# A change to a kernel

A Trainium2 kernel in raw Bass for eight cores. Each change is traced through the code before it is run; then its result is given, and at the end why.

## The inputs

From the reference program:

~~~python
D_MODEL = 1024
BATCH = 8
SEQ = 2048
DEPTH = 2
DEC_BATCH = 128
DEC_SEQ = 1
PAST_LEN = 16384
PAGE_SIZE = 128
N_MIXERS = 2
N_LAYERS_A = (DEPTH + 1) // 2
N_LAYERS_B = DEPTH // 2
D_FF = 2816
CONV_A_WIDTH = 31
CONV_B_WIDTH = 3
RMS_EPS = 1e-6
LN_EPS = 1e-5
FFN_RES_WEIGHT = 0.5
kernel_name = "hybrid_conformer_shortconv_decoder_step"
def setup_inputs(seed: int = 0) -> dict:
    key = jax.random.key(seed)
    ks = iter(jax.random.split(key, 32))
    f32 = jnp.float32
    D = D_MODEL
    def nrm(shape, scale):
        return jax.random.normal(next(ks), shape, f32) * scale
    def gain(shape):
        return 1.0 + 0.02 * jax.random.normal(next(ks), shape, f32)
    return {
        "x_prompt": nrm((BATCH, SEQ, D), 1.0),
        "x_sample": nrm((DEC_BATCH, DEC_SEQ, D), 1.0),
        "state_conv_a": nrm((N_LAYERS_A, DEC_BATCH, CONV_A_WIDTH - 1, D), 1.0),
        "state_conv_b": nrm((N_LAYERS_B, DEC_BATCH, CONV_B_WIDTH - 1, D), 1.0),
        "ffn1_norm": gain((DEPTH, D)),
        "ffn1_w_gate": nrm((DEPTH, D, D_FF), D ** -0.5),
        "ffn1_w_up": nrm((DEPTH, D, D_FF), D ** -0.5),
        "ffn1_w_down": nrm((DEPTH, D_FF, D), D_FF ** -0.5),
        "mix_norm": gain((DEPTH, D)),
        "ffn2_norm": gain((DEPTH, D)),
        "ffn2_w_gate": nrm((DEPTH, D, D_FF), D ** -0.5),
        "ffn2_w_up": nrm((DEPTH, D, D_FF), D ** -0.5),
        "ffn2_w_down": nrm((DEPTH, D_FF, D), D_FF ** -0.5),
        "final_norm": gain((D,)),
        "a_w_pw1": nrm((N_LAYERS_A, D, 2 * D), D ** -0.5),
        "a_b_pw1": nrm((N_LAYERS_A, 2 * D), 0.02),
        "a_w_dw": nrm((N_LAYERS_A, CONV_A_WIDTH, D), CONV_A_WIDTH ** -0.5),
        "a_b_dw": nrm((N_LAYERS_A, D), 0.02),
        "a_ln_g": gain((N_LAYERS_A, D)),
        "a_ln_b": nrm((N_LAYERS_A, D), 0.02),
        "a_w_pw2": nrm((N_LAYERS_A, D, D), D ** -0.5),
        "a_b_pw2": nrm((N_LAYERS_A, D), 0.02),
        "b_w_in": nrm((N_LAYERS_B, D, 3 * D), D ** -0.5),
        "b_w_conv": nrm((N_LAYERS_B, CONV_B_WIDTH, D), CONV_B_WIDTH ** -0.5),
        "b_w_out": nrm((N_LAYERS_B, D, D), D ** -0.5),
    }
~~~

## The kernel

This version passes the check below. Parts that the changes do not touch are left out, as marked.

~~~python
import collections
import contextlib
import numpy as np
import concourse.bass as bass
import concourse.mybir as mybir
from concourse.bass_utils import run_bass_kernel_spmd
F32 = mybir.dt.float32
BF16 = mybir.dt.bfloat16
U8 = mybir.dt.uint8
I16 = mybir.dt.int16
U32 = mybir.dt.uint32
AF = mybir.ActivationFunctionType
# ... lines 13 to 15 left out
D = 1024
DFF = 2816
SEQ = 2048
NSAMP = 16
TT = SEQ + NSAMP
KC = 8
CA_W = 31
CB_W = 3
TILES = [(0, 412), (412, 412), (824, 412), (1236, 412), (1648, 416)]
NT = len(TILES)
# ... lines 26 to 28 left out
FFN_GROUPS = [(0, 6), (6, 8), (14, 8)]
# ... lines 30 to 45 left out
NCONST = 416
PH = 4
# ... lines 48 to 55 left out
NSLOT = 6
SLOT_ELEMS = 2048
HB_W = 2080
O_X = 0
O_XN = O_X + KC * TT * 4
O_HB = O_XN + KC * TT * 2
O_WR = O_HB + KC * HB_W * 2
O_CONST = O_WR + NSLOT * SLOT_ELEMS * 2
O_WQP = O_CONST + NCONST * 4
O_MASK = O_WQP + NG * NTAP * 4
O_ONES = O_MASK + 64
O_ST = O_ONES + 256
O_RS = O_ST + 4096
# ... lines 69 to 78 left out
O_CSB = O_TS + 128
O_QS = O_CSB + 512
O_U = O_S
O_T = O_U + 16384
O_SB = O_T + 8192
# ... lines 84 to 91 stand in the diff
NORMAL_ORDER = [(jj, ti) for jj in range(2) for ti in range(NT)]
FIRST_ORDER = [(0, 0), (0, 1), (1, 0), (1, 1), (0, 2), (1, 2), (0, 3), (1, 3), (0, 4), (1, 4)]
FFN_NORM = [0, 2, 3, 5]
FFN_FIRST_UPDATE = [0, 4, 7, 11]
# ... lines 96 to 98 left out
NORM_GAIN = [C_FFN1N[0], C_MIXN[0], C_FFN2N[0], C_FFN1N[1], C_MIXN[1], C_FFN2N[1], C_FINN]
# ... lines 100 to 103 left out
    def __init__(self, by, name, step=1):
        self.by = by
        self.name = name
        self.step = step
        self.value = {}
        self.place = {}
# ... lines 110 to 113 left out
    def up(self, *key):
        self.total += self.step
        self.clock[self.by] = self.clock.get(self.by, 0) + self.step
        assert self.value.setdefault(key, self.total) == self.total, (self.name, key)
        self.place[key] = self.clock[self.by]
        return self.handle, self.step
    def at(self, *key):
        return self, self.value.get(key, self.step), self.place.get(key, self.step)
# ... lines 122 to 124 left out
    def new(self, *marks):
        out = []
        for mark in marks:
            if mark is None:
                continue
            sig, value, place = mark
            if self.covered.get(sig.by, 0) < place:
                self.covered[sig.by] = place
                out.append((sig.handle, value))
        return out
    def must(self, mark):
        sig, value, place = mark
        self.covered[sig.by] = max(self.covered.get(sig.by, 0), place)
        return sig.handle, value
def weight_units():
    def ffn(f):
        for j0, n in FFN_GROUPS:
# ... lines 142 to 150 left out
    for mp in range(4):
# ... lines 152 to 155 left out
        for kind in "chb":
            yield "bin", kind, cp
    for mp in range(4):
        yield "bout", mp
    yield from ffn(3)
UNITS = list(weight_units())
class Order:
# ... lines 163 to 170 stand in the diff
    def use_banks(self, n):
        self.banks = collections.deque(range(n))
    def bank(self):
        b = self.banks.popleft()
        self.banks.append(b)
        return b
# ... lines 177 to 184 left out
    def queue_norm(self, n, ti, rest=0):
        self.later.append((n, ti, -1))
        for _ in range(rest):
# ... lines 188 to 221 left out
        bank = self.stat()
# ... lines 223 to 239 left out
    def pair_done(self, f, j, last):
        yield "refill", (f, "gate", j - j % 2), last
        yield "refill", (f, "up", j - j % 2), last
    def first_group(self):
# ... lines 244 to 257 left out
        for i, (j, ti) in enumerate(order):
# ... lines 259 to 264 left out
            if i in squares:
                tt, c0 = squares[i]
                for c in range(c0, c0 + 4):
                    yield "square", 0, tt, c
            yield from self.pump(8 if i == 15 else 4)
            if i in sums:
# ... lines 271 to 276 stand in the diff
            for m in range(KC):
                yield (kind,) + key + (m, ti, self.bank())
# ... lines 279 to 283 left out
                elif 0 < ti < NT - 1 and m == 2:
                    self.queue_norm(nxt, ti - 1, 2)
# ... lines 286 to 376 stand in the diff
                yield from self.tiled_final_stage("down", FFN_FIRST_UPDATE[f] + gi, (f, gi))
                for mp in range(4):
                    yield "refill", (f, "down", j0, mp), ("down", f, gi, KC - 1, NT - 1)
# ... lines 380 to 388 left out
        elif c in (5, 7):
            yield "z_mean", i0 + (4 if c == 5 else 6)
        elif c in (6, 8):
# ... lines 392 to 395 left out
        elif c in (3, 4, 6, 8):
# ... lines 397 to 418 left out
        update = None
# ... lines 420 to 472 left out
        for ti in range(1, NT):
# ... lines 474 to 491 left out
        for mp in range(4):
# ... lines 493 to 499 left out
        for ti in range(NT):
# ... lines 501 to 528 left out
        for mp in range(4):
# ... lines 530 to 534 left out
    for step in Order().whole():
# ... lines 536 to 540 left out
SLOT, FOLLOWS = ring_slots()
# ... lines 542 to 547 left out
def emit(nc, signals):
    def din(name, shape):
        return nc.dram_tensor(name, list(shape), F32, kind="ExternalInput").ap()
    def dout(name, shape):
        return nc.dram_tensor(name, list(shape), F32, kind="ExternalOutput").ap()
# ... lines 553 to 568 left out
    nap = dout("nap", [D, 30])
    nas = dout("nas", [D, NSAMP * 30])
    nbp = dout("nbp", [D, 2])
    nbs = dout("nbs", [D, NSAMP * 2])
# ... lines 573 to 580 left out
    psum = es.enter_context(nc.psum_tensor("ps", [128, 8, 512], F32))
    def view(off, shape, dt):
        isz = 4 if dt in (F32, U32) else 2
        n = int(np.prod(shape))
        v = arena[:, off:off + n * isz].bitcast(dt)
        if len(shape) == 2:
            return v.rearrange("p (a b) -> p a b", a=shape[0])
        if len(shape) == 3:
            return v.rearrange("p (a b c) -> p a b c", a=shape[0], b=shape[1])
        return v
    X = view(O_X, [KC, TT], F32)
    XN = view(O_XN, [KC, TT], BF16)
    HB = view(O_HB, [KC, HB_W], BF16)
# ... lines 594 to 596 left out
    ST = view(O_ST, [2, 512], F32)
# ... lines 598 to 604 stand in the diff
    ACCB3 = view(O_RS + 3072, [512], BF16)
    ACCB = view(O_ACCB, [512], BF16)
# ... lines 607 to 637 left out
    CBB = XN[:, 0:4, 1536:2048]
    CQ = XN[:, 4:8, 1536:2048]
    MV = view(O_SQ + 4096, [2, 512], F32)
# ... lines 641 to 655 stand in the diff
    def signal(by, name, step=1):
        sig = signals.setdefault(name, Signal(by, name, step))
        sig.bind(es.enter_context(nc.semaphore(name)), clock)
        return sig
# ... lines 660 to 665 left out
    unit_in = [landing("unit_in%d" % s) for s in range(NSLOT)]
# ... lines 667 to 670 left out
    nas_out = landing("nas_out")
    states_out = landing("states_out")
# ... lines 673 to 675 left out
    produced = signal("pe", "produced")
    sevened = signal("pe", "sevened")
    downed = signal("pe", "downed")
    norm_summed = signal("pe", "norm_summed")
# ... lines 680 to 689 left out
    logged = signal("act", "logged")
# ... lines 691 to 696 stand in the diff
    mean_squared = signal("act", "mean_squared")
# ... lines 698 to 700 left out
    tap2_done = signal("act", "tap2_done")
# ... lines 702 to 709 stand in the diff
    taps_cast = signal("dve", "taps_cast")
# ... lines 711 to 724 left out
    weight_summed = signal("pool", "weight_summed")
# ... lines 726 to 728 left out
    def slot_view(u):
        rows = dict(FFN_GROUPS)[u[2]] if len(u) == 4 else KC
        return WR[:, SLOT[u], 0:rows * 256].rearrange("p (a b) -> p a b", a=rows)
# ... lines 732 to 746 left out
        r0, rows = u[2], dict(FFN_GROUPS)[u[2]]
# ... lines 748 to 750 left out
    def x_before(upd, m, ti):
        return updated.at(upd - 1, m, ti) if upd > 0 else x_piece(ti, m)
    def x_of_norm(n, ti, c):
        for upd, after in NORM_AFTER_UPDATE.items():
# ... lines 755 to 758 left out
        t0, w = TILES[ti]
# ... lines 760 to 797 left out
    def tensor(e):
        waits = Waits()
        new, must = waits.new, waits.must
        freed = {}
        def group(b, w, terms, done, onto=False):
            for k, (lhs, rhs, marks) in enumerate(terms):
                early = new(*marks)
                for x in early[:-1]:
                    e.wait_ge(*x)
                mm = e.matmul(psum[:, b, 0:w], lhs, rhs, start=(k == 0 and not onto), stop=(k == len(terms) - 1),
                              skip_group_check=onto)
                for x in early[-1:]:
                    mm._wait_ge(*x)
            if done is not None:
                mm.then_inc(*done)
# ... lines 813 to 817 left out
        def unit_mark(unit, half=1):
            if unit in UNITS[0:2] and half == 0:
                return half_in[UNITS.index(unit)].at(0)
            return unit_in[SLOT[unit]].at(unit)
        for x in new(ones_set.at(0)):
            e.wait_ge(*x)
        for what, *a in Order().whole():
# ... lines 825 to 849 left out
            elif what == "products":
                f, j, ti, bg, bu = a
                w = TILES[ti][1]
                ug, uu = (f, "gate", j - j % 2), (f, "up", j - j % 2)
                group(bg, w, xn_terms(ug, j % 2, FFN_NORM[f], ti, [unit_mark(ug, j % 2), freed.get(bg)]), None)
                group(bu, w, xn_terms(uu, j % 2, FFN_NORM[f], ti, [unit_mark(uu, j % 2), freed.get(bu)]), produced.up(f, j, ti))
# ... lines 856 to 897 stand in the diff
                j0, n = FFN_GROUPS[gi]
                ud = (f, "down", j0, m // 2)
                wv = slot_view(ud)
                first = [freed.get(b), gated.at(f, j0 + n - 2, ti), gated.at(f, j0 + n - 1, ti), unit_mark(ud)]
# ... lines 902 to 999 left out
    def scalar(e):
        waits = Waits()
        new, must = waits.new, waits.must
# ... lines 1003 to 1011 left out
        for what, *a in Order().whole():
# ... lines 1013 to 1077 left out
            elif what == "norm_apply":
# ... lines 1079 to 1084 left out
                if split_norm(n, ti) and c == KC - 1:
# ... lines 1086 to 1088 left out
                    e.dma_start(out=ydst[:, c - 1:c + 1, t0:t0 + w], in_=X[:, c - 1:c + 1, t0:t0 + w]).then_inc(*stored.up("y", ti, c))
            elif what == "gate":
                f, j, ti, bg, bu, s = a
                w = TILES[ti][1]
                for x in new(st_freed[s]):
                    e.wait_ge(*x)
                e.activation(out=ST[:, s, 0:w], in_=psum[:, bg, 0:w], func=AF.Silu)._wait_ge(
# ... lines 1096 to 1116 stand in the diff
            elif what == "pw1":
                c, ti, ba, bg, s = a
# ... lines 1119 to 1121 left out
                e.activation(out=ST[:, s, 0:w], in_=psum[:, bg, 0:w], func=AF.Sigmoid, bias=ccol(C_BPW1 + 8 + c), scale=1.0)._wait_ge(
# ... lines 1123 to 1200 left out
    def vector(e):
        waits = Waits()
        new, must = waits.new, waits.must
# ... lines 1204 to 1206 left out
        for what, *a in Order().whole():
            if what == "in_squares":
                squares_read = in_summed.at(a[0])
            elif what == "norm_apply":
# ... lines 1211 to 1217 left out
                if split_norm(n, ti):
                    both = psum[:, bank[0]:bank[1] + 1:bank[1] - bank[0], 0:w // 2]
                    of_x = X[:, c, t0:t0 + w].rearrange("p (h t) -> p h t", h=2)
                    for h0, h1 in ((0, 1), (1, 2)) if c == 2 else ((0, 2),):
                        done = e.scalar_tensor_tensor(out=of_x[:, h0:h1, :], in0=of_x[:, h0:h1, :], scalar=ccol(NORM_GAIN[n] + c),
                                                      in1=both[:, h0:h1, :], op0=ALU.mult, op1=ALU.mult)._wait_ge(
                            *must(rooted.at("rms", n, ti, h1 - 1)))
                    done.then_inc(*applied.up(n, ti, c))
                    continue
                e.scalar_tensor_tensor(out=dst[:, c, t0:t0 + w], in0=X[:, c, t0:t0 + w], scalar=ccol(NORM_GAIN[n] + c),
                                       in1=root_of(n, ti, bank), op0=ALU.mult, op1=ALU.mult)._wait_ge(
                    *must(rooted.at("rms", n, ti))).then_inc(*applied.up(n, ti, c))
            elif what == "gate":
                f, j, ti, bg, bu, s = a
                t0, w = TILES[ti]
# ... lines 1233 to 1283 stand in the diff
                    *must(silued.at(f, j + m, ti))).then_inc(*gated.up(f, j + m, ti))
            elif what == "down":
                f, gi, m, ti, b = a
                t0, w = TILES[ti]
                upd = FFN_FIRST_UPDATE[f] + gi
                for x in new(x_before(upd, m, ti)):
                    e.wait_ge(*x)
                if split_norm(NORM_AFTER_UPDATE.get(upd), ti) and m == KC - 1:
                    for h, cols in enumerate(halves(ti)):
                        xh = X[:, m, t0 + cols.start:t0 + cols.stop]
                        e.scalar_tensor_tensor(out=xh, in0=psum[:, b, cols], scalar=0.5, in1=xh, op0=ALU.mult, op1=ALU.add)._wait_ge(
# ... lines 1295 to 1430 left out
            elif what == "bout":
# ... lines 1432 to 1435 left out
                e.tensor_tensor(out=X[:, m, t0:t0 + w], in0=psum[:, b, 0:w], in1=X[:, m, t0:t0 + w], op=ALU.add)._wait_ge(
                    *must(bouted.at(m, ti))).then_inc(*updated.up(BOUT_UPDATE, m, ti))
    def gpsimd(e):
        waits = Waits()
        new, must = waits.new, waits.must
        tile_added = None
# ... lines 1442 to 1448 stand in the diff
            e.wait_ge(*x)
        for half in range(2):
            if half:
                load_x(e, 1)
            for v in range(2):
                c0 = half * 128
                e.dma_start(out=slot_view(UNITS[v])[:, :, c0:c0 + 128], in_=unit_source(UNITS[v])[:, :, c0:c0 + 128]).then_inc(
                    *(unit_in[v].up(UNITS[v]) if half else half_in[v].up(0)))
        for ti in range(2, NT):
# ... lines 1458 to 1460 left out
        for what, *a in Order().whole():
# ... lines 1462 to 1484 left out
            elif what == "norm_apply":
                n, ti, c, bank = a
                if on_pool(n, ti, c):
# ... lines 1488 to 1490 left out
                    e.tensor_tensor(out=X[:, c, t0:t0 + w], in0=X[:, c, t0:t0 + w], in1=pool_root(ti),
                                    op=ALU.mult).then_inc(*pool_applied.up(n, ti, c))
# ... lines 1493 to 1495 left out
            elif what == "refill":
                unit, last = a
                if unit in FOLLOWS:
                    for x in new(behind[last[0]].at(*last[1:])):
# ... lines 1500 to 1531 stand in the diff
                for x in new(evicted.at(i), ln_read[r]):
# ... lines 1533 to 1535 left out
                e.tensor_tensor(out=CQ[:, r, :], in0=cslot(i), in1=cslot(i), op=ALU.mult).then_inc(*ln_squared.up(i))
# ... lines 1537 to 1544 left out
        new = waits.new
# ... lines 1546 to 1707 left out
~~~

## The check

Each version is built for the chip and then run in the instruction-level simulator with its race detector on. The run must end, and the outputs must be finite and agree with the reference within bounds. A version can fail by a data race, a semaphore race, a deadlock, NaN or inf, wrong values, a read of memory that it has not written, or a refusal by the build. The simulator fills memory that was never written with NaN and refuses most reads of bytes that still belong to an earlier tile.

## Change 1, to the kernel above

~~~diff
--- before.py
+++ after.py
@@ -84,8 +84,8 @@
 NPAIR = 2
 TW = TILES[0][1]
 O_TSUM = O_S
-O_WSUM = O_TSUM + NPAIR * 3 * 4 * TW * 2
-O_ACCB = max(O_SB + 4096, O_QS + 512, O_WSUM + 12 * 1024)
+O_WSUM = O_TSUM + NPAIR * 4 * 4 * TW * 2
+O_ACCB = max(O_SB + 4096, O_QS + 512, O_WSUM + 4 * 1024)
 ARENA = O_ACCB + 1024
 X_PIECES = [4, 2, 2, 1, 1]
 SUM_AT = 3
@@ -163,8 +163,10 @@
     def __init__(self):
         self.use_banks(6)
         self.next_stat = 0
-        self.next_set = 0
-        self.sum_set = {}
+        self.sums_ahead = collections.deque()
+        self.sum_place = {}
+        self.made = set()
+        self.aside = collections.deque()
         self.next_st = 0
         self.later = collections.deque()
         self.sum_bank = {}
@@ -271,6 +273,9 @@
                 self.queue_norm(0, sums[i])
             if (j, ti) in ((1, 4), (3, 4), (5, 4)):
                 yield from self.pair_done(0, j, ("products", 0, j, ti))
+                yield from self.next_sums()
+        self.h_sums(0, 0, 0)
+        self.h_sums(0, 0, 1)
     def tiled_final_stage(self, kind, upd, key):
         nxt = NORM_AFTER_UPDATE[upd]
         for ti in range(NT):
@@ -286,91 +291,158 @@
                 elif ti == NT - 1 and m == 1:
                     self.queue_norm(nxt, ti - 1, 1)
         self.queue_norm(nxt, NT - 1)
-    def weight_sums(self, f, j):
-        self.sum_set[f, j] = self.next_set
-        self.next_set ^= 1
-        yield "weight_sums", f, j, self.sum_set[f, j]
-    def seven_products(self, f, j, p):
+    def plain_pair(self, f, j):
+        return j < (6 if f == 0 else 2)
+    def start_sums(self, f):
+        assert not self.sums_ahead
+        self.nsum = 0
+        for gi, (j0, n) in enumerate(FFN_GROUPS):
+            for j in range(j0, j0 + n, 2):
+                if not self.plain_pair(f, j):
+                    self.sums_ahead.extend([(f, "gate", j), (f, "up", j)])
+            if gi < len(FFN_GROUPS) - 1:
+                self.sums_ahead.extend((f, "down", j0, mp) for mp in range(4))
+    def next_sums(self):
+        if self.sums_ahead:
+            unit = self.sums_ahead.popleft()
+            self.sum_place[unit] = self.nsum % 3
+            self.nsum += 1
+            yield "weight_sums", unit, self.sum_place[unit], self.nsum == 3
+    def x_sums(self, f, gi, p, which):
+        for i in which:
+            self.aside.append(("x_sum", f, gi, p, i))
+    def h_sums(self, f, gi, p):
+        for i in (3, 1, 2, 4):
+            self.aside.append(("h_sum", f, gi, p, i))
+    def spare(self, n):
+        for _ in range(n):
+            if self.aside:
+                self.made.add(self.aside[0])
+                yield self.aside.popleft()
+    def seven(self, i, unit, banks, gi, p):
+        f = unit[0]
+        if i in (1, 5, 6, 7, 4):
+            kind = "h_sum" if unit[1] == "down" else "x_sum"
+            for need in {5: [1], 6: [2], 7: [3], 4: [4]}.get(i, []):
+                assert (kind, f, 0 if kind == "x_sum" and need in (1, 3) else gi, p, need) in self.made
+        yield "seven", i, unit, banks, gi, p, self.sum_place[unit]
+    def seven_products(self, f, j, p, release=False):
+        gi = sum(j >= j0 for j0, _ in FFN_GROUPS) - 1
         ga, gb, ua, ub, gc, uc = [self.banks.popleft() for _ in range(6)]
         self.banks.extend((gb, ub, ga, gc, ua, uc))
-        g = "gate", (ga, gb, gc)
-        u = "up", (ua, ub, uc)
-        key = f, j, p, self.sum_set[f, j]
-        yield ("seven", 1) + g + key
-        yield ("first_copy",) + g + key
-        yield ("seven", 2) + g + key
-        yield ("sum11",) + g + key
-        yield ("seven", 1) + u + key
-        yield ("first_copy",) + u + key
-        yield ("seven", 2) + u + key
-        yield ("sum11",) + u + key
+        g = "gate", (ga, gb, gc), f, j, p
+        u = "up", (ua, ub, uc), f, j, p
+        ug = (f, "gate", j), (ga, gb, gc), gi, p
+        uu = (f, "up", j), (ua, ub, uc), gi, p
+        key = f, j, p
+        yield from self.seven(1, *ug)
+        yield ("first_copy",) + g
+        yield from self.seven(2, *ug)
+        yield ("sum11",) + g
+        yield from self.seven(1, *uu)
+        yield ("first_copy",) + u
+        yield from self.seven(2, *uu)
+        yield ("sum11",) + u
         yield ("quarter", 0, 0, gb, ub, 0) + key
-        yield ("seven", 6) + g + key
-        yield ("second_copy",) + g + key
-        yield ("seven", 5) + g + key
-        yield ("seven", 6) + u + key
-        yield ("second_copy",) + u + key
-        yield ("seven", 7) + g + key
-        yield ("third_copy",) + g + key
-        yield ("sum22",) + g + key
-        yield ("seven", 5) + u + key
-        yield ("seven", 7) + u + key
-        yield ("third_copy",) + u + key
-        yield ("sum22",) + u + key
+        yield from self.spare(1)
+        yield from self.seven(6, *ug)
+        yield ("second_copy",) + g
+        yield from self.seven(5, *ug)
+        yield from self.seven(6, *uu)
+        yield ("second_copy",) + u
+        yield from self.seven(7, *ug)
+        yield ("third_copy",) + g
+        yield ("sum22",) + g
+        yield from self.seven(5, *uu)
+        yield from self.seven(7, *uu)
+        yield ("third_copy",) + u
+        yield ("sum22",) + u
         yield ("quarter", 1, 1, gb, ub, 1) + key
-        yield ("seven", 4) + g + key
+        yield from self.spare(1)
+        yield from self.seven(4, *ug)
         yield ("quarter_silu", 1, 0, ga, ua, 0) + key
-        yield ("seven", 3) + g + key
-        yield ("sum12",) + g + key
+        yield from self.seven(3, *ug)
+        yield ("sum12",) + g
         yield ("quarter_silu", 0, 1, gc, uc, 1) + key
-        yield ("seven", 4) + u + key
+        if release:
+            yield from self.next_sums()
+        yield from self.seven(4, *uu)
         yield ("quarter_gate", 1, 0, ga, ua, 0) + key
-        yield ("seven", 3) + u + key
-        yield ("sum12",) + u + key
+        yield from self.seven(3, *uu)
+        yield ("sum12",) + u
         yield ("quarter_gate", 0, 1, gc, uc, 1) + key
+        yield from self.spare(1)
+        if release:
+            yield from self.next_sums()
+    def seven_downs(self, f, gi, mp):
+        a0, b0, a1, b1, c0, c1 = [self.banks.popleft() for _ in range(6)]
+        self.banks.extend((b0, b1, c0, a0, c1, a1))
+        banks = (a0, b0, c0), (a1, b1, c1)
+        unit = f, "down", FFN_GROUPS[gi][0], mp
+        last = gi, mp, banks
+        for i, p, after in ((1, 0, "clone"), (1, 1, "clone"), (5, 0, "22c"), (2, 0, "11"), (6, 0, "12a"), (5, 1, "22c"), (2, 1, "11"),
+                            (6, 1, "12a"), (7, 0, "22a"), (3, 0, "12c"), (7, 1, "22a"), (4, 0, "21"), (3, 1, "12c"), (4, 1, "21")):
+            yield from self.seven(i, unit, banks[p], gi, p)
+            yield "down_clone" if after == "clone" else "down_add", unit, gi, mp, p, banks[p], after
+            if mp == 3:
+                if i == 6:
+                    self.x_sums(f, gi + 1, p, (2,))
+                if i == 4:
+                    self.x_sums(f, gi + 1, p, (4,))
+            if (i, p) in ((6, 1), (3, 0), (4, 0), (4, 1)):
+                yield from self.spare(1)
     def ffn(self, f, hold=3):
         rate = 4 if f == 1 else 2
+        self.start_sums(f)
         for gi, (j0, n) in enumerate(FFN_GROUPS):
+            last = gi == len(FFN_GROUPS) - 1
             if f == 0 and gi == 0:
                 yield from self.first_group()
             for j in range(j0, j0 + n, 2):
                 if f == 0 and gi == 0:
                     continue
-                if j + 2 < j0 + n:
-                    yield from self.weight_sums(f, j + 2)
                 if j == 0:
+                    yield from self.next_sums()
+                    yield from self.next_sums()
                     for it, (jj, ti) in enumerate(FIRST_ORDER):
                         item = yield from self.products(f, jj, ti)
                         yield from self.gate(item)
                         yield from self.pump(rate if it < hold else max(rate, 3), hold=it < hold)
-                        if 4 <= it < 8:
-                            yield "column_sum", f, 0, it - 4
+                        if it == 3:
+                            self.x_sums(f, 0, 0, (3, 1, 2, 4))
+                        yield from self.spare(1)
                     yield from self.pair_done(f, j + 1, ("products", f, j + 1, NT - 1))
+                    yield from self.next_sums()
+                    self.x_sums(f, 0, 1, (3, 1, 2, 4))
                     continue
                 yield from self.seven_products(f, j, 0)
                 if j > 2:
-                    yield from self.seven_products(f, j, 1)
+                    if not last and j + 2 == j0 + n:
+                        self.h_sums(f, gi, 0)
+                    yield from self.seven_products(f, j, 1, release=True)
+                    if not last and j + 2 == j0 + n:
+                        self.h_sums(f, gi, 1)
                 for jj in range(2):
                     item = yield from self.products(f, j + jj, NT - 1)
                     yield from self.gate(item)
-                    if j == 2:
-                        yield "column_sum", f, 1, 2 * jj
-                        yield "column_sum", f, 1, 2 * jj + 1
+                    yield from self.spare(3)
                 if j == 2:
-                    yield from self.seven_products(f, j, 1)
-                    yield from self.pair_done(f, j, ("seven", f, j, 1, "up", 3))
+                    yield from self.seven_products(f, j, 1, release=True)
+                    yield from self.pair_done(f, j, ("seven", (f, "up", j), 1, 3))
                 else:
                     yield from self.pair_done(f, j, ("products", f, j + 1, NT - 1))
-            if gi < len(FFN_GROUPS) - 1:
-                for m in range(KC):
-                    if m == 4:
-                        yield from self.weight_sums(f, j0 + n)
-                    for ti in range(NT):
-                        yield "down", f, gi, m, ti, self.bank()
-                    if f == 0 and gi == 0:
-                        yield "column_sum", 0, m // 4, m % 4
-                    if m % 2 == 1:
-                        yield "refill", (f, "down", j0, m // 2), ("down", f, gi, m, NT - 1)
+            if not last:
+                yield from self.spare(8)
+                for mp in range(4):
+                    yield from self.seven_downs(f, gi, mp)
+                    for m in (2 * mp, 2 * mp + 1):
+                        yield "down", f, gi, m, NT - 1, self.bank()
+                        yield from self.spare(1)
+                        if f == 0 and gi == 0 and m < 4:
+                            self.x_sums(0, 0, m // 2, ((3, 1)[m % 2],))
+                    yield from self.next_sums()
+                    yield "refill", (f, "down", j0, mp), ("down", f, gi, 2 * mp + 1, NT - 1)
+                yield from self.spare(8)
             else:
                 if f == 0:
                     yield ("taps_load",)
@@ -598,7 +670,7 @@
     RS = view(O_RS, [2, 512], F32)
     SQ = view(O_SQ, [KC, 512], BF16)
     SQF = view(O_SQ, [4, 512], F32)
-    TSUM = view(O_TSUM, [NPAIR * 3 * 4, TW], BF16)
+    TSUM = view(O_TSUM, [NPAIR * 4 * 4, TW], BF16)
     SQA = view(O_HB + 4 * HB_W * 2, [7, 512], F32)
     SQ0 = view(O_CB, [8, 512], F32)
     ACCB0 = view(O_HB + 4 * HB_W * 2 + 14336, [512], BF16)
@@ -641,15 +713,21 @@
     ID32 = CONST[:, C_ID32:C_ID32 + 32]
     WDW = CONST[:, C_WDW:C_WDW + KC * CA_W].rearrange("p (c k) -> p c k", c=KC)
     WCB = CONST[:, C_WCB:C_WCB + KC * CB_W].rearrange("p (c k) -> p c k", c=KC)
-    def weight_sum(s, kind, i):
-        n = s * 8 + (0 if kind == "gate" else 4) + i
-        return view(O_WQP + n * 1024 if n < 4 else O_WSUM + (n - 4) * 1024, [4, 128], BF16)
-    def column_sum(p, i):
+    def weight_sum(place, i, rows=4):
+        off = (O_WQP, O_WSUM, O_RS)[place] + i * 1024
+        return view(off, [rows, 128], BF16)
+    def pair_of_tiles(p):
+        return [slice(TILES[ti][0], TILES[ti][0] + TW) for ti in (2 * p, 2 * p + 1)]
+    def x_sum(p, i):
         if i == 1:
-            t0, w = TILES[2 * p + 1]
-            return XN[:, 0:4, t0:t0 + w]
-        n = (p * 3 + {2: 0, 3: 1, 4: 2}[i]) * 4
+            return XN[:, 0:4, pair_of_tiles(p)[1]]
+        n = (p * 4 + {3: 0, 2: 1, 4: 2}[i]) * 4
         return TSUM[:, n:n + 4, :]
+    def h_sum(p, i, rows):
+        if i == 1:
+            return HB[:, 0:rows, pair_of_tiles(p)[1]]
+        n = (p * 4 + {2: 1, 4: 2, 3: 3}[i]) * 4
+        return TSUM[:, n:n + rows, :]
     def ccol(c0, n=1):
         return CONST[:, c0:c0 + n]
     clock = {}
@@ -691,6 +769,7 @@
     rooted = signal("act", "rooted")
     silued = signal("act", "silued")
     copied = signal("act", "copied")
+    cloned = signal("act", "cloned")
     sigmoided = signal("act", "sigmoided")
     state_shifted = signal("act", "state_shifted")
     evicted = signal("act", "evicted")
@@ -702,8 +781,10 @@
     ones_set = signal("dve", "ones_set")
     applied = signal("dve", "applied")
     gated = signal("dve", "gated")
-    column_summed = signal("dve", "column_summed")
+    x_summed = signal("dve", "x_summed")
+    h_summed = signal("dve", "h_summed")
     quarter_summed = signal("dve", "quarter_summed")
+    part_added = signal("dve", "part_added")
     last_updated = signal("dve", "last_updated")
     updated = signal("dve", "updated")
     v_zeroed = signal("dve", "v_zeroed")
@@ -856,42 +937,61 @@
                 freed[bg] = silued.at(f, j, ti)
                 freed[bu] = gated.at(f, j, ti)
             elif what == "seven":
-                i, kind, (ba, bb, bc), f, j, p, s = a
-                n0, n1 = (slice(TILES[ti][0], TILES[ti][0] + TW) for ti in (2 * p, 2 * p + 1))
-                wv = slot_view((f, kind, j))
-                q = f, j, p, kind
+                i, unit, (ba, bb, bc), gi, p, place = a
+                f, kind, j = unit[:3]
+                n0, n1 = pair_of_tiles(p)
+                wv = slot_view(unit)
+                if kind == "down":
+                    r = dict(FFN_GROUPS)[j] // 2
+                    of = HB
+                    summed_at = [None] + [h_summed.at(f, gi, p, t) for t in range(1, 5)]
+                    columns = [None] + [h_sum(p, t, r) for t in range(1, 5)]
+                    ready = {2: [cloned.at(unit, p)], 6: [cloned.at(unit, p)], 7: [part_added.at(unit, p, "12a")],
+                             4: [part_added.at(unit, p, "22a")], 3: [part_added.at(unit, p, "22c")]}.get(i, [])
+                else:
+                    r = 4
+                    of = XN
+                    summed_at = [None] + [x_summed.at(f, 0 if t in (1, 3) else gi, p, t) for t in range(1, 5)]
+                    columns = [None] + [x_sum(p, t) for t in range(1, 5)]
+                    q = f, j, p, kind
+                    ready = {6: [copied.at(*q, 1)], 7: [copied.at(*q, 2)], 4: [copied.at(*q, 3)], 3: [quarter_summed.at(*q, 22)]}.get(i, [])
                 if i == 1:
-                    b, left, right = ba, wv[:, 0:4, 0:128], XN[:, 0:4, n0]
-                    marks = [unit_mark((f, kind, j)), freed.get(ba)]
+                    b, left, right = ba, wv[:, 0:r, 0:128], of[:, 0:r, n0]
+                    marks = [unit_mark(unit), freed.get(ba)]
+                    if kind == "down":
+                        n = dict(FFN_GROUPS)[j]
+                        marks += [freed.get(bb), gated.at(f, j + n - 2, 2 * p), gated.at(f, j + n - 1, 2 * p)]
                 elif i == 2:
-                    b, left, right = bb, wv[:, 4:8, 0:128], XN[:, 4:8, n0]
-                    marks = [freed.get(bb)]
+                    b, left, right = bb, wv[:, r:2 * r, 0:128], of[:, r:2 * r, n0]
+                    marks = [] if kind == "down" else [freed.get(bb)]
                 elif i == 3:
-                    b, left, right = bc, weight_sum(s, kind, 3), XN[:, 4:8, n1]
-                    marks = [weight_summed.at(f, j, kind, 3), quarter_summed.at(*q, 22)]
+                    b, left, right = bc, weight_sum(place, 3, r), of[:, r:2 * r, n1]
+                    marks = [weight_summed.at(unit, 3)]
                 elif i == 4:
-                    b, left, right = ba, wv[:, 4:8, 128:256], column_sum(p, 4)
-                    marks = [column_summed.at(f, p, 4), copied.at(*q, 3)]
+                    b, left, right = ba, wv[:, r:2 * r, 128:256], columns[4]
+                    marks = [summed_at[4]]
                 elif i == 5:
-                    b, left, right = bc, weight_sum(s, kind, 0), column_sum(p, 1)
-                    marks = [weight_summed.at(f, j, kind, 0), column_summed.at(f, p, 1), freed.get(bc)]
+                    b, left, right = bc, weight_sum(place, 0, r), columns[1]
+                    marks = [weight_summed.at(unit, 0), summed_at[1], freed.get(bc)]
                 elif i == 6:
-                    b, left, right = ba, weight_sum(s, kind, 1), column_sum(p, 2)
-                    marks = [weight_summed.at(f, j, kind, 1), column_summed.at(f, p, 2), copied.at(*q, 1)]
+                    b, left, right = ba, weight_sum(place, 1, r), columns[2]
+                    marks = [weight_summed.at(unit, 1), summed_at[2]]
                 else:
-                    b, left, right = ba, weight_sum(s, kind, 2), column_sum(p, 3)
-                    marks = [weight_summed.at(f, j, kind, 2), column_summed.at(f, p, 3), copied.at(*q, 2)]
-                group(b, TW, [(left[:, k, :], right[:, k, :], marks if k == 0 else []) for k in range(4)],
-                      sevened.up(*q, i), onto=i in (3, 4, 6, 7))
-                if i == 3:
-                    if kind == "gate":
-                        freed[ba] = silued.at(f, j + 1, 2 * p)
-                        freed[bb] = silued.at(f, j + 1, 2 * p + 1)
-                        freed[bc] = silued.at(f, j, 2 * p + 1)
-                    else:
-                        freed[ba] = gated.at(f, j + 1, 2 * p)
-                        freed[bb] = gated.at(f, j + 1, 2 * p + 1)
-                        freed[bc] = gated.at(f, j, 2 * p + 1)
+                    b, left, right = ba, weight_sum(place, 2, r), columns[3]
+                    marks = [weight_summed.at(unit, 2), summed_at[3]]
+                group(b, TW, [(left[:, k, :], right[:, k, :], marks + ready if k == 0 else []) for k in range(r)],
+                      sevened.up(unit, p, i), onto=i in (3, 4, 6, 7) or kind == "down" and i == 2)
+                if kind == "down" and i == 4:
+                    upd = FFN_FIRST_UPDATE[f] + gi
+                    m = 2 * unit[3]
+                    freed[ba] = updated.at(upd, m + 1, 2 * p)
+                    freed[bb] = updated.at(upd, m, 2 * p)
+                    freed[bc] = updated.at(upd, m, 2 * p + 1)
+                elif kind != "down" and i == 3:
+                    by = silued if kind == "gate" else gated
+                    freed[ba] = by.at(f, j + 1, 2 * p)
+                    freed[bb] = by.at(f, j + 1, 2 * p + 1)
+                    freed[bc] = by.at(f, j, 2 * p + 1)
             elif what == "down":
                 f, gi, m, ti, b = a
                 t0, w = TILES[ti]
@@ -1096,21 +1196,25 @@
                     *must(produced.at(f, j, ti))).then_inc(*silued.up(f, j, ti))
                 st_freed[s] = gated.at(f, j, ti)
             elif what in ("first_copy", "second_copy", "third_copy"):
-                kind, (ba, bb, bc), f, j, p, s = a
+                kind, (ba, bb, bc), f, j, p = a
                 q = f, j, p, kind
                 row = (0 if kind == "gate" else 1) + (2 if what == "second_copy" else 0)
                 i, n = {"first_copy": (1, 1), "second_copy": (6, 2), "third_copy": (7, 3)}[what]
                 for x in new(tile_added, copy_read[row]):
                     e.wait_ge(*x)
                 e.activation(out=SQF[:, row, 0:TW], in_=psum[:, ba, 0:TW], func=AF.Copy)._wait_ge(
-                    *must(sevened.at(*q, i))).then_inc(*copied.up(*q, n))
+                    *must(sevened.at((f, kind, j), p, i))).then_inc(*copied.up(*q, n))
                 copy_read[row] = quarter_summed.at(*q, {1: 11, 2: 12, 3: 22}[n])
+            elif what == "down_clone":
+                unit, gi, mp, p, (ba, bb, bc), after = a
+                e.activation(out=psum[:, bb, 0:TW], in_=psum[:, ba, 0:TW], func=AF.Copy)._wait_ge(
+                    *must(sevened.at(unit, p, 1))).then_inc(*cloned.up(unit, p))
             elif what in ("quarter", "quarter_silu"):
-                m, n, bg, bu, s, f, j, p, _ = a
+                m, n, bg, bu, s, f, j, p = a
                 ti = 2 * p + n
                 for x in new(st_freed[s]):
                     e.wait_ge(*x)
-                ready = sevened.at(f, j, p, "gate", 4) if (m, n) == (1, 0) else quarter_summed.at(f, j, p, "gate", 10 * m + n + 11)
+                ready = sevened.at((f, "gate", j), p, 4) if (m, n) == (1, 0) else quarter_summed.at(f, j, p, "gate", 10 * m + n + 11)
                 e.activation(out=ST[:, s, 0:TW], in_=psum[:, bg, 0:TW], func=AF.Silu)._wait_ge(
                     *must(ready)).then_inc(*silued.up(f, j + m, ti))
                 st_freed[s] = gated.at(f, j + m, ti)
@@ -1233,51 +1337,85 @@
                 jj = j - max(j0 for j0, _ in FFN_GROUPS if j0 <= j)
                 e.tensor_tensor(out=HB[:, jj, t0:t0 + w], in0=ST[:, s, 0:w], in1=psum[:, bu, 0:w], op=ALU.mult)._wait_ge(
                     *must(silued.at(f, j, ti))).then_inc(*gated.up(f, j, ti))
-            elif what == "column_sum":
-                f, p, step = a
-                n0, n1 = (slice(TILES[ti][0], TILES[ti][0] + TW) for ti in (2 * p, 2 * p + 1))
-                last = 5 if f == 0 else 1
-                if step == 0:
-                    if f == 1:
-                        for x in new(nas_out.at(KC - 1), states_out.at("nap")):
-                            e.wait_ge(*x)
-                    if f == 3:
-                        for x in new(states_out.at("nbs")):
-                            e.wait_ge(*x)
-                    e.tensor_tensor(out=column_sum(p, 3), in0=XN[:, 4:8, n1], in1=XN[:, 0:4, n1],
-                                    op=ALU.subtract).then_inc(*column_summed.up(f, p, 3))
-                elif step == 1:
-                    for x in new(produced.at(f, last, 2 * p + 1)):
-                        e.wait_ge(*x)
-                    e.tensor_tensor(out=column_sum(p, 1), in0=XN[:, 0:4, n1], in1=XN[:, 0:4, n0],
-                                    op=ALU.subtract)._wait_ge(*must(column_summed.at(f, p, 3))).then_inc(*column_summed.up(f, p, 1))
-                elif step == 2:
-                    e.tensor_tensor(out=column_sum(p, 2), in0=XN[:, 4:8, n1], in1=column_sum(p, 1),
-                                    op=ALU.subtract)._wait_ge(*must(column_summed.at(f, p, 1))).then_inc(*column_summed.up(f, p, 2))
-                else:
-                    e.tensor_tensor(out=column_sum(p, 4), in0=XN[:, 4:8, n0], in1=column_sum(p, 2),
-                                    op=ALU.subtract)._wait_ge(*must(column_summed.at(f, p, 2))).then_inc(*column_summed.up(f, p, 4))
+            elif what == "x_sum":
+                f, gi, p, i = a
+                n0, n1 = pair_of_tiles(p)
+                if i == 3 and f == 1:
+                    for x in new(nas_out.at(KC - 1), states_out.at("nap")):
+                        e.wait_ge(*x)
+                if i == 3 and f == 3:
+                    for x in new(states_out.at("nbs")):
+                        e.wait_ge(*x)
+                if i == 1:
+                    for x in new(produced.at(f, 5 if f == 0 else 1, 2 * p + 1), x_summed.at(f, 0, p, 3)):
+                        e.wait_ge(*x)
+                if gi > 0:
+                    for x in new(sevened.at((f, "down", FFN_GROUPS[gi - 1][0], 3), p, 6 if i == 2 else 4)):
+                        e.wait_ge(*x)
+                if i in (2, 4):
+                    for x in new(x_summed.at(f, 0, p, 1) if i == 2 else x_summed.at(f, gi, p, 2)):
+                        e.wait_ge(*x)
+                one, two = {1: (XN[:, 0:4, n1], XN[:, 0:4, n0]), 2: (XN[:, 4:8, n1], x_sum(p, 1)),
+                            3: (XN[:, 4:8, n1], XN[:, 0:4, n1]), 4: (XN[:, 4:8, n0], x_sum(p, 2))}[i]
+                e.tensor_tensor(out=x_sum(p, i), in0=one, in1=two, op=ALU.subtract).then_inc(*x_summed.up(f, gi, p, i))
+            elif what == "h_sum":
+                f, gi, p, i = a
+                j0, n = FFN_GROUPS[gi]
+                r = n // 2
+                n0, n1 = pair_of_tiles(p)
+                if i == 3:
+                    for x in new(gated.at(f, j0 + n - 2, 2 * p + 1), gated.at(f, j0 + n - 1, 2 * p + 1),
+                                 sevened.at((f, "down", FFN_GROUPS[gi - 1][0], 3), p, 7) if gi else None):
+                        e.wait_ge(*x)
+                elif i == 1:
+                    for x in new(gated.at(f, j0 + n - 1, 2 * p), h_summed.at(f, gi, p, 3)):
+                        e.wait_ge(*x)
+                elif (f, gi) != (0, 0):
+                    for x in new(sevened.at((f, "up", j0 + n - 2), p, 6 if i == 2 else 4)):
+                        e.wait_ge(*x)
+                if i in (2, 4):
+                    for x in new(h_summed.at(f, gi, p, 1 if i == 2 else 2)):
+                        e.wait_ge(*x)
+                one, two = {1: (HB[:, 0:r, n1], HB[:, 0:r, n0]), 2: (HB[:, r:n, n1], h_sum(p, 1, r)),
+                            3: (HB[:, r:n, n1], HB[:, 0:r, n1]), 4: (HB[:, r:n, n0], h_sum(p, 2, r))}[i]
+                e.tensor_tensor(out=h_sum(p, i, r), in0=one, in1=two, op=ALU.subtract).then_inc(*h_summed.up(f, gi, p, i))
+            elif what == "down_add":
+                unit, gi, mp, p, (ba, bb, bc), part = a
+                f = unit[0]
+                upd = FFN_FIRST_UPDATE[f] + gi
+                m = 2 * mp + (1 if part in ("21", "22a", "22c") else 0)
+                ti = 2 * p + (0 if part in ("11", "21") else 1)
+                b = {"11": bb, "22c": bc, "12c": bc}.get(part, ba)
+                ready = sevened.at(unit, p, {"11": 2, "22c": 5, "12c": 3, "12a": 6, "22a": 7, "21": 4}[part])
+                before = {"12c": part_added.at(unit, p, "12a"), "22a": part_added.at(unit, p, "22c")}.get(part, x_before(upd, m, ti))
+                done = [part_added.up(unit, p, part)] if part in ("12a", "22c") else [updated.up(upd, m, ti)]
+                t0 = TILES[ti][0]
+                for x in new(before):
+                    e.wait_ge(*x)
+                e.scalar_tensor_tensor(out=X[:, m, t0:t0 + TW], in0=psum[:, b, 0:TW], scalar=0.5, in1=X[:, m, t0:t0 + TW],
+                                       op0=ALU.mult, op1=ALU.add)._wait_ge(*must(ready)).then_inc(*done[0])
             elif what in ("sum11", "sum22", "sum12"):
-                kind, (ba, bb, bc), f, j, p, s = a
+                kind, (ba, bb, bc), f, j, p = a
                 q = f, j, p, kind
+                unit = f, kind, j
                 row = (0 if kind == "gate" else 1) + (2 if what == "sum12" else 0)
                 if what == "sum11":
-                    out, other, ready, mark, n = bb, bb, sevened.at(*q, 2), copied.at(*q, 1), 11
+                    out, other, ready, mark, n = bb, bb, sevened.at(unit, p, 2), copied.at(*q, 1), 11
                 elif what == "sum22":
                     out, other, ready, n = bb, bc, copied.at(*q, 3), 22
                     mark = (silued if kind == "gate" else gated).at(f, j, 2 * p)
                 else:
-                    out, other, ready, mark, n = bc, bc, sevened.at(*q, 3), copied.at(*q, 2), 12
+                    out, other, ready, mark, n = bc, bc, sevened.at(unit, p, 3), copied.at(*q, 2), 12
                 for x in new(mark):
                     e.wait_ge(*x)
                 e.tensor_tensor(out=psum[:, out, 0:TW], in0=SQF[:, row, 0:TW], in1=psum[:, other, 0:TW],
                                 op=ALU.add)._wait_ge(*must(ready)).then_inc(*quarter_summed.up(*q, n))
             elif what in ("quarter", "quarter_gate"):
-                m, n, bg, bu, s, f, j, p, _ = a
+                m, n, bg, bu, s, f, j, p = a
                 ti = 2 * p + n
                 t0 = TILES[ti][0]
                 jj = j + m - max(j0 for j0, _ in FFN_GROUPS if j0 <= j)
-                up = sevened.at(f, j, p, "up", 4) if (m, n) == (1, 0) else quarter_summed.at(f, j, p, "up", 10 * m + n + 11)
+                up = sevened.at((f, "up", j), p, 4) if (m, n) == (1, 0) else quarter_summed.at(f, j, p, "up", 10 * m + n + 11)
                 for x in new(up):
                     e.wait_ge(*x)
                 e.tensor_tensor(out=HB[:, jj, t0:t0 + TW], in0=ST[:, s, 0:TW], in1=psum[:, bu, 0:TW], op=ALU.mult)._wait_ge(
@@ -1442,7 +1580,7 @@
         acc_read = {}
         count = collections.Counter()
         ln_read = [None] * 4
-        set_read = [None] * 2
+        place_read = [None] * 3
         def load_unit(u):
             e.dma_start(out=slot_view(u), in_=unit_source(u)).then_inc(*unit_in[SLOT[u]].up(u))
         for x in new(x_in[0, 0].at(0)):
@@ -1500,32 +1638,31 @@
                         e.wait_ge(*x)
                     load_unit(FOLLOWS[unit])
             elif what == "weight_sums":
-                f, j, s = a
-                if f == 1 and j == 2:
+                unit, place, first_there = a
+                f, kind, j = unit[:3]
+                if unit == (1, "gate", 2):
                     for x in new(nas_out.at(KC - 1), states_out.at("nap")):
                         e.wait_ge(*x)
-                if f == 3 and j == 2:
+                if unit == (3, "gate", 2):
                     for x in new(states_out.at("nbs")):
                         e.wait_ge(*x)
-                for x in new(set_read[s]):
-                    e.wait_ge(*x)
-                for first in range(2):
-                    for kind in ("gate", "up"):
-                        wv = slot_view((f, kind, j))
-                        for x in new(unit_in[SLOT[f, kind, j]].at((f, kind, j))):
-                            e.wait_ge(*x)
-                        s0, s1, s2, s3 = (weight_sum(s, kind, i) for i in range(4))
-                        a11, a21 = wv[:, 0:4, 0:128], wv[:, 0:4, 128:256]
-                        a12, a22 = wv[:, 4:8, 0:128], wv[:, 4:8, 128:256]
-                        if first == 0:
-                            e.tensor_tensor(out=s0, in0=a21, in1=a22, op=ALU.add).then_inc(*weight_summed.up(f, j, kind, 0))
-                            e.tensor_tensor(out=s2, in0=a11, in1=a21, op=ALU.subtract).then_inc(*weight_summed.up(f, j, kind, 2))
-                        else:
-                            e.tensor_tensor(out=s1, in0=s0, in1=a11, op=ALU.subtract)._wait_ge(
-                                *must(weight_summed.at(f, j, kind, 0))).then_inc(*weight_summed.up(f, j, kind, 1))
-                            e.tensor_tensor(out=s3, in0=a12, in1=s1, op=ALU.subtract)._wait_ge(
-                                *must(weight_summed.at(f, j, kind, 1))).then_inc(*weight_summed.up(f, j, kind, 3))
-                set_read[s] = sevened.at(f, j, 1, "up", 3)
+                if first_there:
+                    for x in new(rooted.at("rms", FFN_NORM[f], NT - 1), norm_summed.at(0, 3)):
+                        e.wait_ge(*x)
+                for x in new(place_read[place], unit_in[SLOT[unit]].at(unit)):
+                    e.wait_ge(*x)
+                r = dict(FFN_GROUPS)[j] // 2 if kind == "down" else 4
+                wv = slot_view(unit)
+                s0, s1, s2, s3 = (weight_sum(place, i, r) for i in range(4))
+                a11, a21 = wv[:, 0:r, 0:128], wv[:, 0:r, 128:256]
+                a12, a22 = wv[:, r:2 * r, 0:128], wv[:, r:2 * r, 128:256]
+                e.tensor_tensor(out=s0, in0=a21, in1=a22, op=ALU.add).then_inc(*weight_summed.up(unit, 0))
+                e.tensor_tensor(out=s2, in0=a11, in1=a21, op=ALU.subtract).then_inc(*weight_summed.up(unit, 2))
+                e.tensor_tensor(out=s1, in0=s0, in1=a11, op=ALU.subtract)._wait_ge(
+                    *must(weight_summed.at(unit, 0))).then_inc(*weight_summed.up(unit, 1))
+                e.tensor_tensor(out=s3, in0=a12, in1=s1, op=ALU.subtract)._wait_ge(
+                    *must(weight_summed.at(unit, 1))).then_inc(*weight_summed.up(unit, 3))
+                place_read[place] = sevened.at(unit, 1, 3)
             elif what == "ln_square":
                 (i,) = a
                 r = i % 4
~~~

### Trace

**Step 1. Hunks in order.**
- Layout: TSUM grows to 4 blocks per tile pair. WSUM moves up and shrinks from 12 KiB to 4 KiB. O_ACCB follows.
- Order: one `sums_ahead` queue with three places replaces two weight-sum sets. An `aside` queue carries `x_sum` and `h_sum`. The down products of groups 0 and 1 become seven products on tiles 0 to 3, with `down_clone` and `down_add`.
- Views: `weight_sum(place, i, rows)` at O_WQP, O_WSUM, O_RS; `x_sum`; `h_sum`, whose sum 1 lies in HB.
- Signals: `cloned`, `x_summed`, `h_summed`, `part_added`. `sevened` and `weight_summed` are keyed by unit.
- PE, ACT, DVE and Pool handlers are rewritten to match.

**Step 2. Space.** TW = 412, so one block is 4·412·2 = 3296 bytes. TSUM is 8·3296 = 26368 (was 19776). WSUM ends at O_S + 30464, where it ended at O_S + 32064. The `max` keeps ACCB above O_SB + 4096, O_QS + 512 and the new end. The arena does not grow. Lines 69 to 78 are left out, so nothing is claimed about a further buffer there.

**Step 3. Algebra of the down products.** s0 = a21+a22, s1 = s0−a11, s2 = a11−a21, s3 = a12−s1; T1 = B12−B11, T2 = B22−T1, T3 = B22−B12, and sum 4 is B21−T2. Bank ba holds P1, then P1+P6 (added as "12a"), then +P7 ("22a"), then +P4 ("21"). Bank bc holds P5 ("22c"), then P5+P3 ("12c"). Bank bb holds the clone of P1, then +P2 ("11").
C11 = P1+P2, C12 = P1+P6+P5+P3, C22 = P1+P6+P7+P5, C21 = P1+P6+P7+P4. All four are right, and each `down_add` uses the matching m and ti: "21", "22a", "22c" take m+1, and "11", "21" take tile 2p.

**Step 4. Does P2 add onto an ACT-written bank?** The clone writes bb, then seven 2 runs with `onto`, so `start` is False. The Trainium skill's PSUM page says that ACT writes leave the written-bits alone, and that such a matmul adds only where the bit is set. What left the bits in bb? Six banks rotate. Each was last started by a product of width 412 or 416 on all 128 partitions (products, sevens 1, 2 and 5, plain downs). Those set columns 0:412, and DVE's `sum11` and `sum22` do not clear them. Within the down stage, a bank that was a, b or c last time had full-width writes too. The bits are set, so P2 adds.

**Step 5. Bank order between engines in the down stage.** Seven 1 waits `freed.get(ba)` and `freed.get(bb)`. The clone waits `sevened.at(unit, p, 1)`. Sevens 2 and 6 wait `cloned`; 7 waits "12a", 4 waits "22a", 3 waits "22c". "11" waits seven 2. So no two engines meet in a bank. On exit ba is freed by `updated(m+1, 2p)` = "21", bb by `updated(m, 2p)` = "11", bc by `updated(m, 2p+1)` = "12c". Each is that bank's last reader. The rotation puts b0, b1 first, and the two tile-4 downs take them with those marks.

**Step 6. X read-modify-write on DVE.** "12c" waits `part_added "12a"`, "22a" waits "22c", and the first touches wait `x_before`. Same-engine read-after-write thus has a semaphore wait.

**Step 7. Can Pool wait for a unit that Pool itself loads later?** Assume the ring depth NSLOT = 6: unit k loads at the refill of k−6 (`ring_slots` is left out).
- f = 0: indices d0..d3 = 6..9, g6 = 10. After pair 0, units 6 and 7 are loaded and sum 6 is made; then 8, 9 and sum 7; then 10, 11 and sum 8. In the downs: sum 9 (place 0), 10 (place 1), 11 (place 2), 12 (place 0, loaded by d0's refill).
- Middle, j = 12: the release makes 19 (loaded by 13) and 20 (loaded by 14, after pair 10). Both precede.
- f ≥ 1: sums 2, 3 at the start, 4 after pair 0, then 5 and 6 (6 loaded by unit 0's refill). In the downs 9, 10, 11, 12, with 12 loaded by unit 6.
- End: 24 sums against 27 calls in f = 0, so the `assert not self.sums_ahead` holds.
No self-wait appears.

**Step 8. Places reused.** In f = 0, j = 6 has gate in 1 and up in 2. The mid-product release writes place 1 after gate's seven 3; the last release writes place 2 after up's. `place_read[place] = sevened.at(unit, 1, 3)` is the last reader in both kinds: 5, 6 and 7 of p = 1 precede 3 in each order. With f = 1, gate 4 is place 2, up 4 place 0, and the releases are 2 then 0. The phase holds.

**Step 9. O_RS as place 2.** RS is 4096 bytes and four sums fill it exactly. Could an old root or ACCB3 still be read there? The third `next_sums` follows `pair_done`, whose refill waits on a tile-4 product on PE; that product follows the applied norm. `first_there` adds `rooted` and `norm_summed.at(0, 3)`. The split key concerns norms applied into X in place, which the printed branch shows, not FFN norms into XN. A later norm's write follows PE sums issued after all sevens.

**Step 10. The aside queue and its asserts.** f ≥ 1: x sums of p = 0 are queued at it = 3, and seven spares cover four. Those of p = 1 get three inside seven p = 0 and the fourth in the products. Last pair of a group: h sums p = 0 emit 3, 1, 2 inside p = 1, then six more spares take the other five. f = 0: eight h sums meet `spare(8)`. x sums 3 and 1 of both pairs are out before mp = 3, where sums 2 and 4 of gi+1 are queued at the first possible point and emitted. The `made` tuples have the same form as the asserted ones.

**Step 11. TSUM and HB overlap.** h sums 2 and 4 share blocks 1 and 2 with x sums. They wait `sevened((f,"up",j0+n-2), p, 6 or 4)`, the last x reader. Going back, x sums wait the mp = 3 sevens 6 and 4. h sum 3 has its own block 3 and waits seven 7. h sum 1 overwrites HB rows 0:r of n1 after h sum 3; later, of the gated values of n1, only rows r:n are read (h sum 2 and seven 3). The next group's gates write HB behind a PE product that follows every down. `h_sum` r = 3 for n = 6 matches `slot_view` rows and the loop `range(r)`.

**Step 12. First reads of the S region after the mixers.** x sum 3 waits `nas_out` and `states_out` as the sums did, and Pool waits them at units (1,"gate",2) and (3,"gate",2), the first of each FFN. x sum 3 itself has no direct mark on DVE's normed columns, but the preceding DVE gates waited silued, behind PE products of that tile.

**Step 13. Names and rounding.** Handlers unpack eight fields for `quarter` and five for the copies, as yielded. The refill key ("seven", (f,"up",j), 1, 3) fits the new `sevened` key. `taps_load`'s handler is left out; whether it names an old key is not shown. The down sums are rounded to bf16 like the existing ones, and the outputs are accumulated in fp32; some extra error, no gross change.

**Step 14. Weighing.** No printed line fails. The riskiest new access is seven 2 adding onto the ACT clone in bb; the full-width earlier `start` products close the bits, and `cloned.at(unit, p)` closes the order. What remains is tolerance and the unseen lines. The forecast is a pass.

Verdict before the run: it passes the check (chance of passing: 79 in 100).

### Result

The version failed with a data race.

~~~text
PsumBankConflict: PSUM bank conflict (core 0): PE WRITE(ps) and the earlier DVE READ(ps) both use PSUM bank 0, partitions 0-31, and nothing orders them: the earlier instruction is DVE instruction #86 and engine PE is only synchronized with DVE instructions through #85.
Prior Instruction I-16164 : DVE TensorScalarPtr wait:S[sevened]>=9 out=[dt.float32@arena_set+2476:[[53104, 128], [1, 412]]] in=[dt.float32@ps_set:[[4096, 128], [1, 412]], 0.5, dt.float32@arena_set+2476:[[53104, 128], [1, 412]]] op0=AluOpType.mult reverse0=False op1=AluOpType.add reverse1=False apply_transpose=False is_tensor_scalar_addr=False is_scalar_tensor_tensor=True is_tensor_tensor_scan=False negate_second_output=False  update:S[updated]++1
Current Instruction I-642 :  PE Matmult out=[dt.float32@ps_set:[[4096, 128], [1, 412]]] in=[dt.bfloat16@arena_set+93120:[[106208, 128], [1, 412]], dt.bfloat16@arena_set+67072:[[106208, 128], [1, 128]]] start_tensor_calc=False stop_tensor_calc=False tile_size=(128, 128) tile_position=(0, 0) 
  F
~~~

## Trying a fix

The earlier DVE instruction waits `sevened` >= 9 and adds bank 0 into element 2476 of `X`: 2064 + 412, so m = 1, tile 1. The ninth seven of the first down unit is 7 with p = 0, so this is the `down_add` "22a" reading `ba`. The later PE Matmult is seven 4, adding into the same `ba`; the message is cut. Seven 4 waits `part_added.at(unit, p, "22a")`, but `down_add` raises `part_added` only for "12a" and "22c". "22a" raises `updated.up(upd, m, ti)`. For a key never raised, `Signal.at` falls back to `self.step`, value and place 1, which is already covered. The `ready` line of the change set this off. Seven 4 must wait the mark really raised: `updated` at m = 2·mp + 1, tile 2p + 1. The other two part keys are raised, so they stay.

~~~diff
--- before.py
+++ after.py
@@ -948,5 +948,6 @@
                     columns = [None] + [h_sum(p, t, r) for t in range(1, 5)]
                     ready = {2: [cloned.at(unit, p)], 6: [cloned.at(unit, p)], 7: [part_added.at(unit, p, "12a")],
-                             4: [part_added.at(unit, p, "22a")], 3: [part_added.at(unit, p, "22c")]}.get(i, [])
+                             4: [updated.at(FFN_FIRST_UPDATE[f] + gi, 2 * unit[3] + 1, 2 * p + 1)],
+                             3: [part_added.at(unit, p, "22c")]}.get(i, [])
                 else:
                     r = 4
~~~

Seven 4 now waits for the DVE add that last read `ba`. That add waits only seven 7 and "22c", both issued earlier, so no cycle arises. The key is raised once for each m and tile, and no count or buffer changes. The same line serves all four FFNs and both pairs. What remains is a second fault hidden behind this early stop: the reuse of `O_RS`, the left-out `taps_load` handler, or the tolerance. The rest of the printed order holds, so a pass is more likely. Chance of passing: 77 in 100.

The patched version passed the check.

The pass confirms that seven 4 lacked an order after the "22a" add; the patched version was not run on a chip. The patch cures the fault. It adds only the order that reuse of `ba` needs, and gives up no part of the change, only an overlap that was never safe. The other `part_added` keys waited on, "12a" and "22c", are raised, so the printed `ready` entries for the down sevens hold no further case of this fault.

## Why change 1 failed

The rule: a partial sum that another engine reads between two accumulating matmuls must be read before the next matmul adds to its bank, so that matmul needs a wait, direct or through other waits, that is met only once the read is done. A key that no instruction raises gives no such wait; that part comes from the code, from the `done` line of `down_add` and the fallback in `at`.

Before the change these lines were protected because each down product was a plain group with its own bank. No engine read it half way, and `freed.get(b)` ordered the next use.

A chip is exposed too: the Trainium skill's PSUM page says that a PE write against a VectorE read of one bank and quadrant at once raises an error and spoils the read. P4 could also enter C22 (not run).

The trace in hindsight. Step 5 went wrong. It states "7 waits "12a", 4 waits "22a", 3 waits "22c"" and concludes that "no two engines meet in a bank". It assumed that each key asked for is a key raised, which the printed `done` line and `at` refute for "22a". The waits on "12a" and "22c" are real; the one on "22a" is not, and so the conclusion fails for `ba`. Step 6 had noted that "22a" waits "22c", so "22a" is the last add to that X block, which is the branch raising `updated`.

Step 13 compared unpacked fields and the refill key, but did not match every new `at` key with an `up`. Step 14 then called seven 2 the riskiest access and passed over seven 4. Its sentence "No printed line fails" is false: the printed `ready` entry for seven 4 does. The counts recheck: 30464 bytes, and 24 sums against 27 calls.

To carry over. Where a change adds a signal whose `at` falls back to a default, match every key waited on with the branch that raises that same key, conditional `up` lines included; an unraised key waits at most for the default count, which here was already covered, so no wait was left.
